# A change to a kernel

A Trainium2 kernel in Tile for eight cores. Each change is traced through the code before it is run; then its result is given, and at the end why.

## The inputs

From the reference program:

~~~python
D_MODEL = 1024
BATCH = 1
SEQ = 256
DEPTH = 2
GRID_W = 64
CTX_LEN = 256
D_FF = 2816
N_MOD = 9
N_BRANCH = 3
FOURIER_GROUPS = 4
FOURIER_CH = 64
RET_HEADS = 6
RET_QK = 32
RET_V = 64
RET_CHUNK = 128
DIFF_HEADS = 6
DIFF_QK = 32
DIFF_V = 64
Q_BLOCK = 128
ROPE_BASE = 10000.0
EPS = 1e-6
F_W = FOURIER_GROUPS * FOURIER_CH
RET_QW = RET_HEADS * RET_QK
RET_VW = RET_HEADS * RET_V
DIFF_QW = DIFF_HEADS * 2 * DIFF_QK
DIFF_VW = DIFF_HEADS * DIFF_V
D_IN = F_W + 2 * RET_QW + 2 * RET_VW + 2 * DIFF_QW + DIFF_VW + N_BRANCH * D_MODEL
kernel_name = "hybrid_fourier_retention_diffattn_dit"
_drawn_inputs = setup_float32
def setup_float32(seed: int = 0) -> dict:
    key = jax.random.key(0)
    ks = jax.random.split(key, 20)
    f32 = jnp.float32
    def nrm(k, shape, scale):
        return jax.random.normal(k, shape, f32) * scale
    base_logit = jnp.log(2.0 ** (5.0 + jnp.arange(RET_HEADS, dtype=f32)) - 1.0)
    return {
        "x": nrm(ks[0], (BATCH, SEQ, D_MODEL), 1.0),
        "c": nrm(ks[1], (BATCH, D_MODEL), 1.0),
        "ctx": nrm(ks[2], (BATCH, CTX_LEN, D_MODEL), 1.0),
        "c_ctx": nrm(ks[3], (D_MODEL,), 1.0),
        "w_ada": nrm(ks[4], (DEPTH, D_MODEL, N_MOD * D_MODEL), 0.5 * D_MODEL ** -0.5),
        "b_ada": nrm(ks[5], (DEPTH, N_MOD * D_MODEL), 0.02),
        "norm_g": 1.0 + nrm(ks[6], (DEPTH, 3, D_MODEL), 0.02),
        "ffn_w1": nrm(ks[7], (DEPTH, 2, D_MODEL, D_FF), D_MODEL ** -0.5),
        "ffn_w3": nrm(ks[8], (DEPTH, 2, D_MODEL, D_FF), D_MODEL ** -0.5),
        "ffn_w2": nrm(ks[9], (DEPTH, 2, D_FF, D_MODEL), D_FF ** -0.5),
        "w_in": nrm(ks[10], (DEPTH, D_MODEL, D_IN), D_MODEL ** -0.5),
        "ret_decay_logit": base_logit + nrm(ks[11], (DEPTH, 2, RET_HEADS), 0.01),
        "diff_lambda": nrm(ks[12], (DEPTH, 4, DIFF_QK), 0.1),
        "diff_subln": 1.0 + nrm(ks[13], (DEPTH, DIFF_V), 0.02),
        "w_branch_f": nrm(ks[14], (DEPTH, F_W, D_MODEL), F_W ** -0.5),
        "w_branch_r": nrm(ks[15], (DEPTH, RET_VW, D_MODEL), RET_VW ** -0.5),
        "w_branch_d": nrm(ks[16], (DEPTH, DIFF_VW, D_MODEL), DIFF_VW ** -0.5),
        "w_out": nrm(ks[17], (DEPTH, D_MODEL, D_MODEL), D_MODEL ** -0.5),
        "final_g": 1.0 + nrm(ks[18], (D_MODEL,), 0.02),
    }
def setup_float32(seed=0):
    import zlib
    import numpy as np
    out = dict(_drawn_inputs(seed))
    spreads = {}
    factors = {'norm_g': 5.538, 'diff_subln': 26.972, 'final_g': 8.547}
    for name, (base, spread) in spreads.items():
        noise = np.random.default_rng([zlib.crc32(name.encode()), seed]).standard_normal(out[name].shape)
        drawn = base * np.exp(spread * noise) if base else spread * noise
        out[name] = jnp.asarray(drawn.astype(out[name].dtype))
    for name, factor in factors.items():
        out[name] = (out[name] * factor).astype(out[name].dtype)
    return out
def setup_inputs():
    return {k: jnp.asarray(v).astype(jnp.bfloat16) for k, v in setup_float32(0).items()}
~~~

## The kernel

This version passes the check below. Parts that the changes do not touch are left out, as marked.

~~~python
import math
import numpy as np
import ml_dtypes
from concourse import mybir, bass
ALL = ("core_a", "core_b", "hbm")
D = 1024
# ... lines 7 to 14 stand in the diff
        "w_branch_f": (None, None, ALL),
        "w_branch_r": (None, None, ALL),
        "w_branch_d": (None, None, ALL),
        "w_out": (None, ALL, None),
    }
def _tables():
    L = 256
    order = np.array([32 * s + 16 * t + q for t in range(2) for s in range(8) for q in range(16)])
    pos = order.astype(np.float64)
    inv_r = 10000.0 ** (-np.arange(0, 32, 2) / 32.0)
    inv_a = 10000.0 ** (-np.arange(0, 16, 2) / 16.0)
    rows = (order // 64).astype(np.float64)
    cols = (order % 64).astype(np.float64)
# ... lines 28 to 40 left out
    big = np.concatenate([tabA, tabB, tabC, delta.reshape(128, 512)], 1).astype(np.float32)
    ang = 2 * np.pi * np.outer(order, order) / L
    cl = np.cos(ang) / 16.0
    sl = -np.sin(ang) / 16.0
    lt = np.stack([cl.reshape(2, 128, L), sl.reshape(2, 128, L)], 0)
    lt = lt.transpose(2, 0, 1, 3).reshape(128, 4 * L)
    angc = 2 * np.pi * np.outer(np.arange(64), np.arange(64)) / 64
    cc, sc = np.cos(angc) / 8.0, np.sin(angc) / 8.0
    cst = np.concatenate(
        [np.concatenate([cc[:, 32 * h:32 * h + 32], sc[:, 32 * h:32 * h + 32]], 1) for h in range(2)], 1
    )
    ident = np.eye(128)
    sel = np.tile(np.eye(16), (8, 1))
# ... lines 54 to 60 stand in the diff
    f16 = mybir.dt.float16
    f32 = mybir.dt.float32
    AF = mybir.ActivationFunctionType
    ALU = mybir.AluOpType
    AX = mybir.AxisListType
    G = [list(range(8))]
    V, S, T, P = nc.vector, nc.scalar, nc.tensor, nc.gpsimd
# ... lines 68 to 77 stand in the diff
    def wdma(out, in_):
        i = nc.sync.dma_start(out=out, in_=in_)
        ins_ = i.ins if hasattr(i, "ins") else i
        if len(chain) >= DEPTH:
            tc.add_manual_dep(ins_, chain[-DEPTH].name,
                              mybir.DependencyInfo(mybir.DependencyClass.Sync, mybir.DependencyReason.DATA),
                              reason="pace weight loads")
        chain.append(ins_)
        return i
    def nm(b):
        uid[0] += 1
        return f"{b}_{uid[0]}"
    with tc.sbuf_pool(name="const", bufs=1) as cp, tc.sbuf_pool(name="wts", bufs=1) as wp, \
            tc.sbuf_pool(name="act", bufs=2) as ap, tc.psum_pool(name="ps", bufs=8) as pp:
        def ps(dt=f32):
            return pp.tile([128, 512 if dt == f32 else 1024], dt, name=nm("ps"), tag="ps")
        def at(shape, dt, tag, bufs=2):
            return ap.tile(shape, dt, name=nm(tag), tag=tag, bufs=bufs)
# ... lines 96 to 116 stand in the diff
        ident = small[:, 0:128]
        blk = small[:, 128:256]
# ... lines 119 to 128 stand in the diff
            w = wp.tile([128, 8, n], bf, name=f"wada{l}_{p}", tag=f"wada{p}" if p in (0, 4) else "wadam", bufs=1 if p in (0, 4) else 2)
            src = ins["w_ada"][l].rearrange("(k p) f -> p k f", p=128)
            if p < 4:
                src = src[:, :, 2048 * p:2048 * (p + 1)][:, :, bass.ds(pid * 256, 256)]
            else:
# ... lines 134 to 153 stand in the diff
            W["ffn", l, f] = (w1, w3, w2)
        def load_mix(l):
            wm = wp.tile([128, 8, 640], bf, name=f"wm{l}", tag="wm", bufs=1)
            src = ins["w_in"][l].rearrange("(k p) f -> p k f", p=128)
            def seg(dst, base, n, total, idx):
                wdma(wm[:, :, dst:dst + n], src[:, :, base:base + total][:, :, bass.ds(idx * n, n)])
# ... lines 160 to 164 left out
            seg(448, 0, 64, 256, pid // 2)
# ... lines 166 to 171 left out
            for w0, n, rows, nme in ((8, 2, 128, "w_branch_f"), (0, 4, 96, "w_branch_r"), (4, 4, 96, "w_branch_d")):
                bsrc = ins[nme][l].rearrange("(r a c) n -> a r c n", a=n, c=16)
                for a in range(n):
                    wdma(wb[0:rows, w0 + a, :], bsrc[a])
            wo = wp.tile([128, D], bf, name=f"wo{l}", tag="wo", bufs=1)
            wdma(wo[:], ins["w_out"][l])
            W["mix", l] = (wm, wg, wb, wo)
        def prep_mix(l):
            wm = W["mix", l][0]
            for k in range(0, 8, 4):
                ks = slice(k, k + 4)
                for (s0, d0, grp, hw) in ((0, 128, 4, 16), (64, 192, 8, 8), (320, 256, 8, 8)):
                    a = wm[:, ks, s0:s0 + grp * hw].rearrange("p k (g h) -> p k g h", h=hw)
                    b = wm[:, ks, d0:d0 + grp * hw].rearrange("p k (g h) -> p k g h", h=hw)
# ... lines 186 to 193 stand in the diff
        tabA, tabB, tabC = big[:, 0:256], big[:, 256:512], big[:, 512:768]
        delta = big[:, 768:1280]
        cst = ct([128, 64], bf, "cst")
        wdma(cst[:], cst_d[:, bass.ds((pid % 2) * 64, 64)])
        wdma(small[:, 400:1424], small_d[:, 400:1424])
        lg_raw = ct([128, 4, 1], bf, "lg_raw")
        wdma(lg_raw[:], ins["ret_decay_logit"].rearrange("l d h -> (l d) h")[:, bass.ds(hd, 1)].partition_broadcast(128))
        lv = ct([128, 256], bf, "lv")
# ... lines 202 to 207 stand in the diff
        load_ffn(1, 0)
# ... lines 209 to 229 stand in the diff
                mods[l, s] = ct([128, 9, 8], f32, f"mods{l}{s}")
        def ada(l, plist):
            np_ = sum(2 if p < 4 else 1 for p in plist)
            pt = ps()
            i = 0
            for p in plist:
                for a in range(2 if p < 4 else 1):
                    for k in range(8):
                        T.matmul(pt[:, 4 * i:4 * i + 4], lhsT=wada[l, p][:, k, 128 * a:128 * a + 128],
                                 rhs=sc[:, k, :], start=(k == 0), stop=(k == 7))
                    i += 1
            mine = at([128, 2 * np_], f32, f"mmine{np_}", 1)
            pv4 = pt[:, 0:4 * np_].rearrange("p (i h s) -> p i h s", h=2, s=2)
            mv = mine[:].rearrange("p (i s) -> p i s", s=2)
            V.tensor_copy(mv, pv4[:, :, 0, :])
            V.tensor_tensor(out=mv, in0=mv, in1=pv4[:, :, 1, :], op=ALU.add)
            every = at([128, 8, 2 * np_], f32, f"mall{np_}", 1)
            with tc.collective(replica_groups=G, shared_outs=[every[:]], sems=1, stream="m") as cc:
                inc = cc.remote_dma_broadcast_einops(every[:], mine[:], remote_sem=cc.sems[0], repeat="R p f -> S p R f")
                cc.wait_inc(cc.sems[0], inc, acquire=[every[:]])
            ev = every[:].rearrange("p r (i s) -> p r i s", s=2)
            bias = bg if l == 0 else bg2
            i = 0
            for p in plist:
                for s in range(2):
                    if p < 4:
                        V.tensor_tensor(
                            out=mods[l, s][:, 2 * p:2 * p + 2, :].rearrange("p j k -> p (j k)").rearrange("p (r a) -> p r a", a=2),
                            in0=ev[:, :, i:i + 2, s],
                            in1=bias[:, 16 * p:16 * p + 16].rearrange("p (r a) -> p r a", a=2), op=ALU.add)
                    else:
                        V.tensor_tensor(out=mods[l, s][:, 8, :], in0=ev[:, :, i, s], in1=bias[:, 64:72], op=ALU.add)
                i += 2 if p < 4 else 1
        Acoef, Gcoef = {}, {}
        def derive_A(l, n):
            for s in range(2):
                a = ct([128, 8], f32, f"A{l}{n}{s}")
# ... lines 267 to 272 stand in the diff
                a = ct([128, 8], f32, f"G{l}{n}{s}")
# ... lines 274 to 287 stand in the diff
        def norm_stats(s, A):
# ... lines 289 to 308 stand in the diff
            w = 512 if hl else 256
            hb = at([128, 512], f16, f"hb{s}", 1)
            hv = hb[:, 0:256].rearrange("p (k t) -> p k t", k=8)
            if hl:
                V.tensor_tensor(out=xn[:], in0=xn[:], in1=bk(B), op=ALU.add)
                V.tensor_copy(hv, xn[:])
                V.tensor_tensor(out=hb[:, 256:512].rearrange("p (k t) -> p k t", k=8), in0=xn[:], in1=hv, op=ALU.subtract)
            else:
                V.tensor_tensor(out=hv, in0=xn[:], in1=bk(B), op=ALU.add)
            hg = at([128, 8, 512], f16, f"hg{s}", 1)
            hgw = hg[:].rearrange("p r w -> p (r w)")[:, 0:8 * w].rearrange("p (r w) -> p r w", r=8)
            with tc.collective(replica_groups=G, shared_outs=[hg[:]], sems=1, stream=STR[s]) as cc:
                inc = cc.remote_dma_broadcast_einops(hgw, hb[:, 0:w], remote_sem=cc.sems[0], repeat="R p f -> S p R f")
                cc.wait_inc(cc.sems[0], inc, acquire=[hg[:]])
            return hgw.rearrange("p r (k t q) -> p k t r q", t=2, q=16)
        def send_y(s, y, hl=False):
            w = 4096 if hl else 2048
            rv = at([128, 4096], f16, f"hg{s}", 1)
            with tc.collective(replica_groups=G, shared_outs=[rv[:]], sems=1, stream=STR[s]) as cc:
                inc = cc.remote_dma_broadcast_einops(
                    rv[:, 0:w], y[:, 0:w], remote_sem=cc.sems[0], rearrange="R (S q) f -> S (R q) f")
                cc.wait_inc(cc.sems[0], inc, acquire=[rv[:]])
            return rv, w
        def residual(s, rvw, l, n):
            rv, w = rvw
            pt = ps()
# ... lines 335 to 343 left out
        def down(s, gs, wsl, hl=False, mid=None):
            y = at([128, 4096], f16, f"y{s}", 1)
            n = len(gs)
            for t in range(2):
                if t == 1 and mid is not None:
                    mid()
                for h in range(2):
                    pt = ps()
# ... lines 352 to 362 left out
        def ffn_up(s, hg, l, f):
            w1, w3, w2 = W["ffn", l, f]
            hl = l == 0 and f == 0
            nk = 16 if hl else 8
            gs, idx = [], []
            for mi, (m0, mw) in enumerate(MT):
# ... lines 369 to 382 left out
                else:
                    V.scalar_tensor_tensor(out=g[0:mw, 0:256], in0=t[0:mw, :], scalar=1.0 / 32, in1=pa[0:mw, 256:512], op0=ALU.mult, op1=ALU.mult)
                    gs.append(g[0:mw, 0:256])
                    idx.append(mi)
            return gs, (lambda i: w2[0:MT[idx[i]][1], idx[i], :]), hl
        z = ct([128, 4], f32, "z")
        za = ct([128, 4], f32, "za")
        lg = ct([128, 4], f32, "lg")
        nlg = ct([128, 4], f32, "nlg")
        lg256 = ct([128, 4], f32, "lg256")
        lam_init = [0.8 - 0.6 * math.exp(-0.3 * l) for l in range(2)]
        lvp = ct([128, 4, 32], f32, "lvp")
        lsum = ct([128, 4], f32, "lsum")
# ... lines 396 to 401 stand in the diff
            S.activation(za[:], za[:], AF.Exp)
            S.activation(za[:], za[:], AF.Ln, bias=1.0)
            V.tensor_scalar(out=lg[:], in0=z[:], scalar1=0.0, scalar2=None, op0=ALU.min)
            V.tensor_tensor(out=lg[:], in0=lg[:], in1=za[:], op=ALU.subtract)
            V.tensor_scalar(out=nlg[:], in0=lg[:], scalar1=-1.0, scalar2=None, op0=ALU.mult)
            V.tensor_scalar(out=lg256[:], in0=lg[:], scalar1=256.0, scalar2=None, op0=ALU.mult)
            lv4 = lv[:].rearrange("p (a b d) -> p a b d", b=2, d=32)
            V.tensor_tensor(out=lvp[:], in0=lv4[:, :, 0, :], in1=lv4[:, :, 1, :], op=ALU.mult)
            V.reduce_sum(lsum[:], lvp[:], axis=AX.X)
            S.activation(lsum[:], lsum[:], AF.Exp)
            l2 = lsum[:].rearrange("p (l a) -> p l a", a=2)
            V.tensor_tensor(out=nlam[:], in0=l2[:, :, 1], in1=l2[:, :, 0], op=ALU.subtract)
# ... lines 414 to 417 left out
        def decay(l):
            f_, b_ = 2 * l, 2 * l + 1
            d = at([128, 4, 256], f32, "D", 1)
            t1 = at([128, 512], f32, "ropeA", 1)
            dx = d[:, 2:4, :].rearrange("p a b -> p (a b)")
            dc = d[:, 0:2, :].rearrange("p a b -> p (a b)")
            V.tensor_scalar(out=t1[:], in0=delta, scalar1=lg[:, f_:f_ + 1], scalar2=None, op0=ALU.mult)
            V.scalar_tensor_tensor(out=t1[:], in0=delta, scalar=nlg[:, b_:b_ + 1], in1=t1[:], op0=ALU.mult, op1=ALU.min)
            S.activation(t1[:], t1[:], AF.Exp)
            V.scalar_tensor_tensor(out=dx, in0=delta, scalar=0.0, in1=t1[:], op0=ALU.is_equal, op1=ALU.add)
            t2 = at([128, 512], f32, "ropeC", 1)
            S.activation(t2[:], delta, AF.Exp, scale=lg[:, f_:f_ + 1], bias=lg256[:, f_:f_ + 1])
            S.activation(dc, delta, AF.Exp, scale=nlg[:, b_:b_ + 1], bias=lg256[:, b_:b_ + 1])
            V.tensor_tensor(out=dc, in0=dc, in1=t2[:], op=ALU.add)
            Dm[l] = d
        SCL = 32.0 ** -0.5
        def project(l, s, hg, kv):
            wm = W["mix", l][0]
            kr, kd, vt = kv
# ... lines 437 to 439 left out
            def proj(dst, col, m, lo=False):
                nk = 16 if (lo and hl) else 8
# ... lines 442 to 447 left out
            res = {}
# ... lines 449 to 458 left out
            if full:
                qa = at([32, 256], f16, f"qa{s}", 1)
                qd = at([128, 2, 256], f16, f"qd{s}", 1)
                res["qa"], res["qd"] = qa, qd
            if s == 0:
# ... lines 464 to 476 left out
                split(kd[:, :, 256:512], tcc[64:128, :])
            else:
                S.activation(kr[0:32, 0:256], pa[32:64, 0:256], AF.Copy, scale=SCL)
                if full:
                    V.tensor_copy(qa[0:32, :], pa[0:32, 0:256])
                    split(qd, pa[64:128, 0:256])
                pc = ps()
                proj(pc[64:128, 0:256], 320, 64, True)
                split(kd[:, :, 0:256], pc[64:128, 0:256])
            if not full:
                return None
            pd = ps()
            proj(pd[:, 0:256], 384, 128)
# ... lines 490 to 498 stand in the diff
            res["X"], res["uT"] = X, uT
            return res
        def gates(l, s, hg):
            wg = W["mix", l][1]
            gt = at([128, 3, 256], f32, f"gt{s}", 1)
            for b in range(3):
                pg = ps()
                for k in range(8):
# ... lines 507 to 516 stand in the diff
            fab = at([128, 128], f16, f"fab{s}", 1)
            S.copy(fab[:], fa[:, 0:128])
            fy = ps()
            n = 0
            for t in range(2):
                for j in range(2):
                    T.matmul(fy[0:32, 0:256], lhsT=fab[:, 64 * t + 32 * j:64 * t + 32 * j + 32],
                             rhs=small[:, LT + 512 * j + 256 * t:LT + 512 * j + 256 * t + 256], start=(n == 0), stop=(n == 3))
# ... lines 525 to 564 stand in the diff
            for t in range(nt):
# ... lines 566 to 577 stand in the diff
                i1 = cc.remote_dma_broadcast_einops(fg[:], fT[:], remote_sem=cc.sems[0], repeat="R (a c) t -> S (R c) a t", sizes={"a": 2, "c": 16})
                i2 = cc.remote_dma_broadcast_einops(og[:], o[:], remote_sem=cc.sems[0], repeat="R (a c) t -> S (R c) a t", sizes={"a": 8, "c": 16})
                cc.wait_inc(cc.sems[0], i1 + i2, acquire=[og[:], fg[:]])
            return og, fg
        def merge(l, s, gt, og, fg):
            wb, wo = W["mix", l][2], W["mix", l][3]
            acc = None
            for b, (w0, n, src, rows) in enumerate(((8, 2, fg, 128), (0, 4, og, 96), (4, 4, og, 96))):
                pm = ps()
                for i in range(n):
                    si = i if b < 2 else 4 + i
                    T.matmul(pm[:, 0:256], lhsT=wb[0:rows, w0 + i, :], rhs=src[0:rows, si, :], start=(i == 0), stop=(i == n - 1))
                V.scalar_tensor_tensor(out=gt[:, b, :], in0=gt[:, b, :], scalar=1.0, in1=pm[:, 0:256], op0=ALU.add, op1=ALU.mult)
            V.tensor_tensor(out=gt[:, 0, :], in0=gt[:, 0, :], in1=gt[:, 1, :], op=ALU.add)
# ... lines 592 to 605 stand in the diff
            u = ffn_up(0, hg[0], l, f)
            residual(1, rv[1], l, n)
            def nrm():
                hg[1] = norm_gather(1, *after)
            rv[0] = down(0, *u, mid=nrm)
# ... lines 611 to 661 stand in the diff
        for k in range(8):
            T.transpose(pt[0:32, 128 * k:128 * k + 128], fb[:, k, :], ident)
        ob = at([32, 1024], bf, "rT0", 1)
        V.tensor_copy(ob[:], pt[0:32, :])
        oa = at([128, 2048], bf, "y0", 1)
        with tc.collective(replica_groups=G, shared_outs=[oa[:]], sems=1, stream="x") as cc:
            inc = cc.remote_dma_broadcast_einops(oa[:], ob[:], remote_sem=cc.sems[0], repeat="R (t q) f -> S (R q) (t f)", sizes={"t": 2, "q": 16})
# ... lines 669 to 672 left out
~~~

## The check

Each version is built for the chip and then run in the instruction-level simulator with its race detector on. The run must end, and the outputs must be finite and agree with the reference within bounds. A version can fail by a data race, a semaphore race, a deadlock, NaN or inf, wrong values, a read of memory that it has not written, or a refusal by the build. The simulator fills memory that was never written with NaN and refuses most reads of bytes that still belong to an earlier tile. Tile gives a tile its slot at its first write; tiles of one tag take their slots in the order in which the code first writes them, while other ready work may be reordered; a deadlock over slots is found when the kernel is built.

## Change 1, to the kernel above

~~~diff
--- before.py
+++ after.py
@@ -7,8 +7,6 @@
 FF = 352
 def input_shard_spec():
     return {
-        "x": (None, ALL, None),
-        "ctx": (None, ALL, None),
         "ffn_w1": (None, None, None, ALL),
         "ffn_w3": (None, None, None, ALL),
         "ffn_w2": (None, None, ALL, None),
@@ -54,7 +52,11 @@
     blk = np.kron(np.eye(2), np.ones((64, 64))) / 64.0
     ones = np.ones((128, 128)) / 1024.0
     small = np.concatenate([ident, blk, ones, sel, lt], 1)
-    return big, small.astype(ml_dtypes.bfloat16), np.concatenate([cst, cst], 0).astype(ml_dtypes.bfloat16)
+    hi = np.float32(np.asarray(1e-6).astype(ml_dtypes.bfloat16))
+    eps = np.ones((2, 384))
+    eps[0, 0:128] = hi
+    eps[1, 0:128] = 1e-6 - float(hi)
+    return eps.astype(ml_dtypes.bfloat16), big, small.astype(ml_dtypes.bfloat16), np.concatenate([cst, cst], 0).astype(ml_dtypes.bfloat16)
 def kernel(tc, ins, outs):
     nc = tc.nc
     bf = mybir.dt.bfloat16
@@ -68,10 +70,11 @@
     out = outs[0]
     pid = nc.partition_id()
     hd = nc.snap(pid % 6) if hasattr(nc, "snap") else pid % 6
-    big_np, small_np, cst_np = _tables()
+    eps_np, big_np, small_np, cst_np = _tables()
     big_d = nc.inline_tensor(big_np, name="tab_big")
     small_d = nc.inline_tensor(small_np, name="tab_small")
     cst_d = nc.inline_tensor(cst_np, name="tab_cst")
+    eps_d = nc.inline_tensor(eps_np, name="tab_eps")
     uid = [0]
     chain = []
     DEPTH = 3
@@ -96,21 +99,20 @@
         def ct(shape, dt, name):
             return cp.tile(shape, dt, name=name)
         i32 = mybir.dt.int32
-        def rsqrt(src, n, tag):
-            m = at([128, n], f32, tag + "m", 1)
+        def rsqrt(m, n, tag):
             y = at([128, n], f32, tag + "y", 1)
             a = at([128, n], f32, tag + "a", 1)
-            V.tensor_scalar(out=m[:], in0=src, scalar1=1e-6, scalar2=None, op0=ALU.add)
-            V.tensor_scalar(out=a[:].bitcast(i32), in0=m[:].bitcast(i32), scalar1=1, scalar2=None, op0=ALU.arith_shift_right)
-            V.tensor_scalar(out=y[:].bitcast(i32), in0=a[:].bitcast(i32), scalar1=-1.0, scalar2=float(0x5F375A86), op0=ALU.mult, op1=ALU.add)
-            for _ in range(2):
-                V.tensor_tensor(out=a[:], in0=y[:], in1=y[:], op=ALU.mult)
-                V.scalar_tensor_tensor(out=a[:], in0=a[:], scalar=-0.5, in1=m[:], op0=ALU.mult, op1=ALU.mult)
-                V.scalar_tensor_tensor(out=y[:], in0=a[:], scalar=1.5, in1=y[:], op0=ALU.add, op1=ALU.mult)
+            V.tensor_scalar(out=y[:].bitcast(i32), in0=m.bitcast(i32), scalar1=-0.5, scalar2=float(0x5F375A86), op0=ALU.mult, op1=ALU.add)
+            V.tensor_tensor(out=a[:], in0=y[:], in1=y[:], op=ALU.mult)
+            V.tensor_tensor(out=a[:], in0=a[:], in1=m, op=ALU.mult)
+            V.scalar_tensor_tensor(out=a[:], in0=a[:], scalar=-10.0 / 3.0, in1=a[:], op0=ALU.add, op1=ALU.mult)
+            V.scalar_tensor_tensor(out=y[:], in0=a[:], scalar=5.0, in1=y[:], op0=ALU.add, op1=ALU.mult)
             return y
         rowsA = ct([128, 128], bf, "rowsA")
-        rowsB = ct([88, 128], bf, "rowsB")
+        rowsB = ct([72, 128], bf, "rowsB")
+        rowsC = ct([16, 128], bf, "rowsC")
         small = ct([128, 1424], bf, "small")
+        epst = ct([2, 384], bf, "epst")
         ident16 = ct([128, 128], f16, "ident16")
         xs = ct([32, 1024], bf, "xs_in")
         cs_ = ct([32, 1024], bf, "cs_in")
@@ -119,10 +121,6 @@
         ones = small[:, 256:384]
         sel = small[:, 384:400]
         LT = 400
-        nc.sync.dma_start(out=rowsB[72:80, :], in_=ins["c"].rearrange("o (t p) -> (o t) p", p=128))
-        nc.sync.dma_start(out=rowsB[80:88, :], in_=ins["c_ctx"].rearrange("(t p) -> t p", p=128))
-        nc.sync.dma_start(out=rowsB[0:72, :], in_=ins["b_ada"][1].rearrange("(t p) -> t p", p=128))
-        nc.scalar.dma_start(out=small[:, 0:400], in_=small_d[:, 0:400])
         wada = {}
         def load_ada(l, p):
             n = 256 if p < 4 else 128
@@ -134,20 +132,27 @@
                 src = src[:, :, 8192:9216][:, :, bass.ds(pid * 128, 128)]
             wdma(w[:], src)
             wada[l, p] = w
+        nc.sync.dma_start(out=rowsC[0:8, :], in_=ins["c"].rearrange("o (t p) -> (o t) p", p=128))
+        nc.sync.dma_start(out=rowsC[8:16, :], in_=ins["c_ctx"].rearrange("(t p) -> t p", p=128))
+        load_ada(0, 0)
+        nc.scalar.dma_start(out=small[:, 0:400], in_=small_d[:, 0:400])
+        raw = {}
+        for s, nme in ((1, "ctx"), (0, "x")):
+            raw[s] = at([128, 2, 1024], bf, f"y{s}", 1)
+            src = ins[nme][0].rearrange("(s t q) f -> t s q f", t=2, q=16)
+            for t in range(2):
+                nc.scalar.dma_start(out=raw[s][:, t, :], in_=src[t])
+        nc.sync.dma_start(out=rowsA[0:72, :], in_=ins["b_ada"][0].rearrange("(t p) -> t p", p=128))
+        nc.sync.dma_start(out=rowsA[72:120, :], in_=ins["norm_g"].rearrange("l n (t p) -> (l n t) p", p=128))
+        nc.sync.dma_start(out=rowsA[120:128, :], in_=ins["final_g"].rearrange("(t p) -> t p", p=128))
         V.tensor_copy(ident16[:], ident)
-        load_ada(0, 0)
-        nc.scalar.dma_start(out=xs[:], in_=ins["x"][0])
-        nc.scalar.dma_start(out=cs_[:], in_=ins["ctx"][0])
-        nc.scalar.dma_start(out=rowsA[0:72, :], in_=ins["b_ada"][0].rearrange("(t p) -> t p", p=128))
-        nc.scalar.dma_start(out=rowsA[72:120, :], in_=ins["norm_g"].rearrange("l n (t p) -> (l n t) p", p=128))
-        nc.scalar.dma_start(out=rowsA[120:128, :], in_=ins["final_g"].rearrange("(t p) -> t p", p=128))
         W = {}
         def load_ffn(l, f):
             w1 = wp.tile([128, 8, FF], bf, name=f"w1_{l}{f}", tag="w1", bufs=3)
             w3 = wp.tile([128, 8, FF], bf, name=f"w3_{l}{f}", tag="w3", bufs=3)
             w2 = wp.tile([128, 3, D], bf, name=f"w2_{l}{f}", tag="w2", bufs=3)
-            for w, nme in ((w1, "ffn_w1"), (w3, "ffn_w3")):
-                for k in (0, 4):
+            for k in (0, 4):
+                for w, nme in ((w1, "ffn_w1"), (w3, "ffn_w3")):
                     wdma(w[:, k:k + 4, :], ins[nme][l, f][128 * k:128 * k + 512].rearrange("(k p) f -> p k f", p=128))
             for i, r in ((0, 128), (1, 128), (2, 96)):
                 wdma(w2[0:r, i, :], ins["ffn_w2"][l, f][128 * i:128 * i + r, :])
@@ -186,8 +191,12 @@
                     for o in range(2):
                         S.copy(b[:, :, o::2, :], a[:, :, 1 - o::2, :])
         load_ffn(0, 0)
-        for p in range(1, 5):
-            load_ada(0, p)
+        load_ada(0, 1)
+        load_ada(0, 2)
+        wdma(xs[:], ins["x"][0][bass.ds(pid * 32, 32), :])
+        wdma(cs_[:], ins["ctx"][0][bass.ds(pid * 32, 32), :])
+        wdma(epst[:], eps_d[:])
+        wdma(rowsB[:], ins["b_ada"][1].rearrange("(t p) -> t p", p=128))
         load_mix(0)
         big = ct([128, 1280], f32, "big")
         wdma(big[:], big_d[:])
@@ -202,6 +211,8 @@
         wdma(lv[:], ins["diff_lambda"].rearrange("l a d -> (l a d)").partition_broadcast(128))
         sub_raw = ct([128, 2], bf, "sub_raw")
         wdma(sub_raw[64:128, :], ins["diff_subln"].rearrange("l v -> v l"))
+        load_ada(0, 3)
+        load_ada(0, 4)
         load_ffn(0, 1)
         for p in range(5):
             load_ada(1, p)
@@ -209,21 +220,25 @@
         load_mix(1)
         load_ffn(1, 1)
         bg = ct([128, 128], f32, "bg")
-        bg2 = ct([128, 88], f32, "bg2")
+        bg2 = ct([128, 72], f32, "bg2")
+        cT = ct([128, 16], f32, "cT")
         pt = ps(bf)
-        T.transpose(pt[:, 0:88], rowsB[:], ident[0:88, 0:88])
-        V.tensor_copy(bg2[:], pt[:, 0:88])
-        pt = ps(bf)
-        T.transpose(pt[:, 0:128], rowsA[:], ident)
-        V.tensor_copy(bg[:], pt[:, 0:128])
+        T.transpose(pt[:, 0:16], rowsC[:], ident[0:16, 0:16])
+        V.tensor_copy(cT[:], pt[:, 0:16])
         th = ct([128, 16], f32, "th_c")
-        S.activation(th[:], bg2[:, 72:88], AF.Tanh, scale=0.5)
-        V.scalar_tensor_tensor(out=th[:], in0=th[:], scalar=1.0, in1=bg2[:, 72:88], op0=ALU.add, op1=ALU.mult)
+        S.activation(th[:], cT[:], AF.Tanh, scale=0.5)
+        V.scalar_tensor_tensor(out=th[:], in0=th[:], scalar=1.0, in1=cT[:], op0=ALU.add, op1=ALU.mult)
         V.tensor_scalar(out=th[:], in0=th[:], scalar1=0.5, scalar2=None, op0=ALU.mult)
         sc = ct([128, 8, 4], f16, "sc")
         thv = th[:].rearrange("p (s k) -> p k s", s=2)
         V.tensor_copy(sc[:, :, 0:2], thv)
         V.tensor_tensor(out=sc[:, :, 2:4], in0=thv, in1=sc[:, :, 0:2], op=ALU.subtract)
+        fg_s = ct([128, 8], f32, "fg_s")
+        def small_params():
+            pt = ps(bf)
+            T.transpose(pt[:, 0:128], rowsA[:], ident)
+            V.tensor_copy(bg[:], pt[:, 0:128])
+            V.tensor_scalar(out=fg_s[:], in0=bg[:, 120:128], scalar1=0.375, scalar2=None, op0=ALU.mult)
         mods = {}
         for l in range(2):
             for s in range(2):
@@ -267,6 +282,8 @@
                 off = 72 + (l * 3 + n) * 8
                 V.scalar_tensor_tensor(out=a[:], in0=mods[l, s][:, 3 * n + 1, :], scalar=1.0, in1=bg[:, off:off + 8],
                                        op0=ALU.add, op1=ALU.mult)
+                if l + n > 0:
+                    V.tensor_scalar(out=a[:], in0=a[:], scalar1=0.375, scalar2=None, op0=ALU.mult)
                 Acoef[l, n, s] = (a[:], mods[l, s][:, 3 * n, :])
         def derive_G(l, n):
             for s in range(2):
@@ -274,14 +291,53 @@
                 V.tensor_scalar(out=a[:], in0=mods[l, s][:, 3 * n + 2, :], scalar1=0.5 if n == 1 else 8.0, scalar2=None, op0=ALU.mult)
                 Gcoef[l, n, s] = a[:]
         STR = ["x", "c"]
-        xT = []
-        for s, src in enumerate((xs, cs_)):
-            pt = ps(bf)
-            for k in range(8):
-                T.transpose(pt[:, 32 * k:32 * k + 32], src[:, 128 * k:128 * k + 128], ident[0:32, 0:32])
-            t = ct([128, 8, 32], f32, f"xT{s}")
-            V.tensor_copy(t[:].rearrange("p k t -> p (k t)"), pt[:, 0:256])
-            xT.append(t)
+        xT = [ct([128, 8, 32], f32, f"xT{s}") for s in range(2)]
+        def own_rows():
+            for s, src in enumerate((xs, cs_)):
+                pt = ps(bf)
+                for k in range(8):
+                    T.transpose(pt[:, 32 * k:32 * k + 32], src[:, 128 * k:128 * k + 128], ident[0:32, 0:32])
+                V.tensor_copy(xT[s][:].rearrange("p k t -> p (k t)"), pt[:, 0:256])
+        def first_stats(s):
+            ss = at([128, 2], f32, f"ss{s}", 1)
+            for t in range(2):
+                junk = at([128, 1024], bf, "rT0" if t == 0 else "aT0", 1)
+                if t == 0:
+                    S.activation(junk[:], raw[s][:, t, :], AF.Square, accum_out=ss[:, t:t + 1])
+                else:
+                    V.scalar_tensor_tensor(out=junk[:], in0=raw[s][:, t, :], scalar=1.0, in1=raw[s][:, t, :], op0=ALU.mult, op1=ALU.mult,
+                                           accum_out=ss[:, t:t + 1])
+            V.tensor_scalar(out=ss[:], in0=ss[:], scalar1=1.0 / 1024, scalar2=1e-6, op0=ALU.mult, op1=ALU.add)
+            r = rsqrt(ss[:], 2, f"r0{s}")
+            V.tensor_scalar(out=r[:], in0=r[:], scalar1=0.375, scalar2=None, op0=ALU.mult)
+            dgs = []
+            for t in range(2):
+                dg = at([128, 2, 128], f16, f"dg{s}", 2)
+                V.tensor_scalar(out=dg[:, 0, :], in0=ident, scalar1=r[:, t:t + 1], scalar2=None, op0=ALU.mult)
+                V.scalar_tensor_tensor(out=dg[:, 1, :], in0=ident, scalar=r[:, t:t + 1], in1=dg[:, 0, :], op0=ALU.mult, op1=ALU.subtract)
+                dgs.append(dg)
+            return dgs
+        def first_h(s, dg):
+            A, B = Acoef[0, 0, s]
+            hg = at([128, 8, 512], f16, f"hg{s}", 1)
+            hv = hg[:].rearrange("p r (j t) -> p (r j) t", j=2)
+            for kk in range(4):
+                pt = ps()
+                for k in (2 * kk, 2 * kk + 1):
+                    for t in range(2):
+                        for j in range(2):
+                            o = 256 * (k % 2) + 128 * t
+                            T.matmul(pt[:, o:o + 128], lhsT=raw[s][:, t, 128 * k:128 * k + 128], rhs=dg[t][:, j, :], start=(j == 0), stop=(j == 1))
+                for k in (2 * kk, 2 * kk + 1):
+                    src = pt[:, 256 * (k % 2):256 * (k % 2) + 256]
+                    t32 = at([128, 256], f32, f"ft{s}", 2)
+                    S.activation(t32[:], src, AF.Identity, scale=A[:, k:k + 1], bias=B[:, k:k + 1])
+                    if k % 2 == 0:
+                        V.tensor_copy(hv[:, k, :], t32[:])
+                    else:
+                        S.copy(hv[:, k, :], t32[:])
+                    V.tensor_tensor(out=hv[:, 8 + k, :], in0=t32[:], in1=hv[:, k, :], op=ALU.subtract)
+            return hv
         def bk(ap_):
             return ap_.unsqueeze(2).to_broadcast([128, 8, 32])
         stat = {}
@@ -289,20 +345,16 @@
             sq = at([128, 8, 32], bf, f"sq{s}", 1)
             S.activation(sq[:], xT[s][:], AF.Square)
             xa = at([128, 8, 32], f32, f"xn{s}", 1)
-            if A is not None:
-                V.tensor_tensor(out=xa[:], in0=xT[s][:], in1=bk(A), op=ALU.mult)
+            V.tensor_tensor(out=xa[:], in0=xT[s][:], in1=bk(A), op=ALU.mult)
             pt = ps()
+            T.matmul(pt[:, 0:32], lhsT=epst[:, 0:128], rhs=epst[:, 128:160], start=True, stop=False)
             for k in range(8):
-                T.matmul(pt[:, 0:32], lhsT=ones, rhs=sq[:, k, :], start=(k == 0), stop=(k == 7))
+                T.matmul(pt[:, 0:32], lhsT=ones, rhs=sq[:, k, :], start=False, stop=(k == 7))
             r = rsqrt(pt[:, 0:32], 32, f"rq{s}")
             return xa, r
-        def norm_gather(s, l, n, pre=None):
+        def norm_gather(s, l, n):
             A, B = Acoef[l, n, s]
-            if pre is None:
-                xa, r = norm_stats(s, A)
-            else:
-                xa, r = pre
-                V.tensor_tensor(out=xa[:], in0=xT[s][:], in1=bk(A), op=ALU.mult)
+            xa, r = norm_stats(s, A)
             xn = at([128, 8, 32], f32, f"gy{s}", 1)
             V.tensor_tensor(out=xn[:], in0=xa[:], in1=r[:].unsqueeze(1).to_broadcast([128, 8, 32]), op=ALU.mult)
             hl = l == 0 and n < 2
@@ -396,6 +448,9 @@
         nlam = ct([128, 2], f32, "nlam")
         subl = ct([128, 2], f32, "subl")
         def aux():
+            pt = ps(bf)
+            T.transpose(pt[:, 0:72], rowsB[:], ident[0:72, 0:72])
+            V.tensor_copy(bg2[:], pt[:, 0:72])
             V.tensor_copy(z[:], lg_raw[:].rearrange("p a o -> p (a o)"))
             V.tensor_scalar(out=za[:], in0=z[:], scalar1=-1.0, scalar2=None, op0=ALU.mult)
             V.tensor_tensor(out=za[:], in0=za[:], in1=z[:], op=ALU.min)
@@ -490,9 +545,9 @@
             X = at([128, 256], f32, f"X{s}", 1)
             gh = at([64, 256], f32, f"gh{s}", 1)
             S.activation(X[0:64, :], pd[0:64, 0:256], AF.Tanh, scale=0.5)
-            S.activation(gh[:], pd[0:64, 0:256], AF.Copy, scale=0.5)
+            S.activation(gh[:], pd[0:64, 0:256], AF.Copy, scale=0.1875)
             V.scalar_tensor_tensor(out=X[0:64, :], in0=X[0:64, :], scalar=1.0, in1=gh[:], op0=ALU.add, op1=ALU.mult)
-            V.memset(X[64:128, :], 1.0)
+            V.memset(X[64:128, :], 0.375)
             V.tensor_scalar(out=X[64:128, :], in0=X[64:128, :], scalar1=subl[64:128, l:l + 1], scalar2=None, op0=ALU.mult)
             uT = at([128, 256], f16, f"uT{s}", 1)
             V.tensor_copy(uT[64:128, :], pd[64:128, 0:256])
@@ -507,10 +562,8 @@
                     T.matmul(pg[:, 0:256], lhsT=wg[:, k, b, :], rhs=hg[:, k], start=(k == 0), stop=(k == 7))
                 S.activation(gt[:, b, :], pg[:, 0:256], AF.Tanh, scale=0.5)
             return gt
-        def heads(l, s, res, kv):
-            kr, kd, vt = kv
-            qa, qd, X, uT = res["qa"], res["qd"], res["X"], res["uT"]
-            nt = 4 if s == 0 else 2
+        def fourier(s, res):
+            uT = res["uT"]
             fa = ps()
             for t in range(2):
                 T.matmul(fa[:, 64 * t:64 * t + 64], lhsT=uT[64:128, 128 * t:128 * t + 128], rhs=cst[64:128, :], start=True, stop=True)
@@ -525,40 +578,74 @@
                     n += 1
             fT = at([32, 256], f16, f"fT{s}", 1)
             S.copy(fT[:], fy[0:32, 0:256])
-            aT = at([128, nt, 256], f16, f"aT{s}", 1)
+            res["fT"] = fT
+        def scores(l, s, res, kv):
+            kr, kd, vt = kv
+            qa, qd = res["qa"], res["qd"]
+            nt = 4 if s == 0 else 2
             nk = 128 * nt
-            for qt in range(2):
-                pr = at([128, 2, nk], f16, f"pr{s}", 1)
-                mx = at([128, 2], f32, f"mx{s}", 2)
-                sm = at([128, 2], f32, f"sm{s}", 2)
-                pss = []
+            mx = at([128, 4], f32, f"mx{s}", 1)
+            sm = at([128, 4], f32, f"sm{s}", 1)
+            pairs = ((0, 0), (1, 0), (0, 1)) if l == 0 else ((0, 0),)
+            prs = [at([128, 2, nk], f16, f"pr{s}", 2) for _ in range(2)]
+            if nt == 2:
+                banks = [ps(), ps()]
+                dst = [[banks[m][:, 256 * qt:256 * qt + 256] for m in range(2)] for qt in range(2)]
+            else:
+                dst = [[ps()[:], ps()[:]] for _ in range(2)]
+            def score(qt, m):
+                p0 = 64 + 32 * m
+                for i, (qi, ki) in enumerate(pairs):
+                    T.matmul(dst[qt][m], lhsT=qd[p0:p0 + 32, qi, 128 * qt:128 * qt + 128], rhs=kd[p0:p0 + 32, ki, 0:nk],
+                             start=(i == 0), stop=(i == len(pairs) - 1), tile_position=(p0, 0))
+            def soft(qt):
+                c = 2 * qt
                 for m in range(2):
-                    p0 = 64 + 32 * m
-                    sp = ps()
-                    pairs = ((0, 0), (1, 0), (0, 1)) if l == 0 else ((0, 0),)
-                    for i, (qi, ki) in enumerate(pairs):
-                        T.matmul(sp[:, 0:nk], lhsT=qd[p0:p0 + 32, qi, 128 * qt:128 * qt + 128], rhs=kd[p0:p0 + 32, ki, 0:nk],
-                                 start=(i == 0), stop=(i == len(pairs) - 1), tile_position=(p0, 0))
-                    V.reduce_max(mx[:, m:m + 1], sp[:, 0:nk], axis=AX.X)
-                    pss.append(sp)
+                    S.activation(prs[qt][:, m, :], dst[qt][m], AF.Exp, scale=SCL, bias=mx[:, c + m:c + m + 1], accum_out=sm[:, c + m:c + m + 1])
+            if nt == 2:
+                for m in range(2):
+                    for qt in range(2):
+                        score(qt, m)
+                    V.reduce_max(mx[:, m::2], banks[m][:].rearrange("p (m k) -> p m k", m=2), axis=AX.X)
                 V.tensor_scalar(out=mx[:], in0=mx[:], scalar1=-SCL, scalar2=None, op0=ALU.mult)
-                for m in range(2):
-                    S.activation(pr[:, m, :], pss[m][:, 0:nk], AF.Exp, scale=SCL, bias=mx[:, m:m + 1], accum_out=sm[:, m:m + 1])
-                V.reciprocal(sm[:], sm[:])
-                V.tensor_scalar(out=sm[:, 1:2], in0=sm[:, 1:2], scalar1=nlam[:, l:l + 1], scalar2=None, op0=ALU.mult)
-                a = at([128, nk], f16, f"a{s}", 2)
-                V.tensor_scalar(out=pr[:, 0, :], in0=pr[:, 0, :], scalar1=sm[:, 0:1], scalar2=None, op0=ALU.mult)
-                V.scalar_tensor_tensor(out=a[:], in0=pr[:, 1, :], scalar=sm[:, 1:2], in1=pr[:, 0, :], op0=ALU.mult, op1=ALU.add)
-                tp = ps(f16)
-                for t in range(nt):
-                    T.transpose(tp[:, 128 * t:128 * t + 128], a[:, 128 * t:128 * t + 128], ident16[:])
-                S.copy(aT[:, :, 128 * qt:128 * qt + 128], tp[:, 0:nk].rearrange("p (t q) -> p t q", q=128))
+                soft(0)
+                soft(1)
+            else:
+                for qt in range(2):
+                    c = 2 * qt
+                    for m in range(2):
+                        score(qt, m)
+                        V.reduce_max(mx[:, c + m:c + m + 1], dst[qt][m], axis=AX.X)
+                    V.tensor_scalar(out=mx[:, c:c + 2], in0=mx[:, c:c + 2], scalar1=-SCL, scalar2=None, op0=ALU.mult)
+                    soft(qt)
             rT = at([128, nt, 256], bf, f"rT{s}", 1)
             d = Dm[l]
-            for t in range(nt):
+            for t in range(0, nt, 2):
                 rp = ps()
-                T.matmul(rp[:, 0:256], lhsT=kr[0:32, 128 * t:128 * t + 128], rhs=qa[0:32, :], start=True, stop=True)
-                V.tensor_tensor(out=rT[:, t, :], in0=rp[:, 0:256], in1=d[:, (4 - nt) + t, :], op=ALU.mult)
+                for u in (0, 1):
+                    T.matmul(rp[:, 256 * u:256 * u + 256], lhsT=kr[0:32, 128 * (t + u):128 * (t + u) + 128], rhs=qa[0:32, :], start=True, stop=True)
+                V.tensor_tensor(out=rT[:, t:t + 2, :], in0=rp[:].rearrange("p (a b) -> p a b", a=2), in1=d[:, (4 - nt) + t:(6 - nt) + t, :], op=ALU.mult)
+            res["prs"], res["sm"], res["rT"] = prs, sm, rT
+        def weigh(l, s, res):
+            nt = 4 if s == 0 else 2
+            prs, sm = res["prs"], res["sm"]
+            aT = at([128, nt, 256], f16, f"aT{s}", 1)
+            for qt in range(2):
+                c = 2 * qt
+                V.reciprocal(sm[:, c:c + 2], sm[:, c:c + 2])
+                dg = at([128, 2, 128], f16, f"dg{s}", 2)
+                V.tensor_scalar(out=dg[:, 0, :], in0=ident16[:], scalar1=sm[:, c:c + 1], scalar2=None, op0=ALU.mult)
+                V.tensor_scalar(out=dg[:, 1, :], in0=ident16[:], scalar1=sm[:, c + 1:c + 2], scalar2=nlam[:, l:l + 1], op0=ALU.mult, op1=ALU.mult)
+                tp = ps()
+                for t in range(nt):
+                    for m in range(2):
+                        T.matmul(tp[:, 128 * t:128 * t + 128], lhsT=prs[qt][:, m, 128 * t:128 * t + 128], rhs=dg[:, m, :], start=(m == 0), stop=(m == 1))
+                S.copy(aT[:, :, 128 * qt:128 * qt + 128], tp[:, 0:128 * nt].rearrange("p (t q) -> p t q", q=128))
+            res["aT"] = aT
+        def values(s, res, kv):
+            vt = kv[2]
+            nt = 4 if s == 0 else 2
+            rT, aT = res["rT"], res["aT"]
             po = ps()
             for t in range(nt):
                 T.matmul(po[0:64, 0:256], lhsT=vt[:, t, 0:64], rhs=rT[:, t, :], start=(t == 0), stop=(t == nt - 1))
@@ -566,12 +653,16 @@
                 T.matmul(po[64:128, 0:256], lhsT=vt[:, t, 64:128], rhs=aT[:, t, :], start=(t == 0), stop=(t == nt - 1))
             sq = at([128, 256], bf, f"osq{s}", 1)
             S.activation(sq[:], po[:, 0:256], AF.Square)
+            res["po"], res["sq"] = po, sq
+        def readout(s, res):
+            po, X, fT = res["po"], res["X"], res["fT"]
             pq = ps()
-            T.matmul(pq[:, 0:256], lhsT=blk, rhs=sq[:], start=True, stop=True)
+            T.matmul(pq[:, 0:256], lhsT=epst[:, 0:128], rhs=epst[:, 128:384], start=True, stop=False)
+            T.matmul(pq[:, 0:256], lhsT=blk, rhs=res["sq"][:], start=False, stop=True)
+            V.tensor_tensor(out=X[:], in0=X[:], in1=po[:, 0:256], op=ALU.mult)
             rs = rsqrt(pq[:, 0:256], 256, "ro")
-            V.tensor_tensor(out=rs[:], in0=rs[:], in1=X[:], op=ALU.mult)
             o = at([128, 256], f16, f"o{s}", 1)
-            V.tensor_tensor(out=o[:], in0=rs[:], in1=po[:, 0:256], op=ALU.mult)
+            V.tensor_tensor(out=o[:], in0=rs[:], in1=X[:], op=ALU.mult)
             og = at([128, 8, 256], f16, f"y{s}", 1)
             fg = at([128, 2, 256], f16, f"fgx{s}", 1)
             with tc.collective(replica_groups=G, shared_outs=[og[:], fg[:]], sems=1, stream=STR[s]) as cc:
@@ -592,14 +683,17 @@
             mx = at([128, 256], f16, f"mixd{s}", 1)
             V.tensor_tensor(out=mx[:], in0=gt[:, 0, :], in1=gt[:, 2, :], op=ALU.add)
             return down(s, [mx[:]], lambda i: wo[:])
-        pre = [norm_stats(i, None) for i in (0, 1)]
+        hg, rv = {}, {}
+        dgc = first_stats(1)
+        small_params()
         ada(0, [0])
         derive_A(0, 0)
-        hg, rv = {}, {}
-        for s in (1, 0):
-            hg[s] = norm_gather(s, 0, 0, pre[s])
-        def pair(l, f, n, after, mid=None):
+        hg[1] = first_h(1, dgc)
+        dgx = first_stats(0)
+        def pair(l, f, n, after, mid=None, xh=None):
             u = ffn_up(1, hg[1], l, f)
+            if xh is not None:
+                hg[0] = xh()
             rv[1] = down(1, *u)
             if mid is not None:
                 mid()
@@ -611,51 +705,64 @@
             residual(0, rv[0], l, n)
             hg[0] = norm_gather(0, *after)
         def ada_rest():
-            ada(0, [1, 2, 3, 4])
+            ada(0, [1, 2])
             derive_G(0, 0)
             derive_A(0, 1)
             derive_G(0, 1)
-            derive_A(0, 2)
-            derive_G(0, 2)
+            own_rows()
             aux()
             decay(0)
             prep_mix(0)
-        def ada_next():
-            ada(1, [0, 1, 2, 3, 4])
-            for n in range(3):
-                derive_A(1, n)
-                derive_G(1, n)
-            decay(1)
         def kv_tiles():
             return (at([32, 512], f16, "kr", 1), at([128, 2, 512], f16, "kd", 1), at([128, 4, 128], f16, "vt", 1))
-        pair(0, 0, 0, (0, 1), ada_rest)
+        pair(0, 0, 0, (0, 1), ada_rest, lambda: first_h(0, dgx))
         kv = kv_tiles()
         r, gt, og = {}, {}, {}
         r[1] = project(0, 1, hg[1], kv)
-        og[1] = heads(0, 1, r[1], kv)
+        ada(0, [3, 4])
+        derive_A(0, 2)
+        derive_G(0, 2)
+        scores(0, 1, r[1], kv)
+        fourier(1, r[1])
         r[0] = project(0, 0, hg[0], kv)
+        weigh(0, 1, r[1])
+        values(1, r[1], kv)
+        scores(0, 0, r[0], kv)
         gt[1] = gates(0, 1, hg[1])
-        og[0] = heads(0, 0, r[0], kv)
+        og[1] = readout(1, r[1])
+        fourier(0, r[0])
+        ada(1, [0, 1, 2])
         gt[0] = gates(0, 0, hg[0])
+        weigh(0, 0, r[0])
+        values(0, r[0], kv)
+        og[0] = readout(0, r[0])
         rv[1] = merge(0, 1, gt[1], *og[1])
         rv[0] = merge(0, 0, gt[0], *og[0])
+        ada(1, [3, 4])
+        for n in range(3):
+            derive_A(1, n)
+            derive_G(1, n)
         residual(1, rv[1], 0, 1)
         hg[1] = norm_gather(1, 0, 2)
         residual(0, rv[0], 0, 1)
         hg[0] = norm_gather(0, 0, 2)
-        pair(0, 1, 2, (1, 0), ada_next)
+        pair(0, 1, 2, (1, 0), lambda: decay(1))
         pair(1, 0, 0, (1, 1), lambda: prep_mix(1))
         kv = kv_tiles()
         project(1, 1, hg[1], kv)
         r = project(1, 0, hg[0], kv)
-        og = heads(1, 0, r, kv)
+        scores(1, 0, r, kv)
+        fourier(0, r)
         gt = gates(1, 0, hg[0])
+        weigh(1, 0, r)
+        values(0, r, kv)
+        og = readout(0, r)
         rv = merge(1, 0, gt, *og)
         residual(0, rv, 1, 1)
         h = norm_gather(0, 1, 2)
         u = ffn_up(0, h, 1, 1)
         residual(0, down(0, *u), 1, 2)
-        xn, rr = norm_stats(0, bg[:, 120:128])
+        xn, rr = norm_stats(0, fg_s[:])
         fb = at([128, 8, 32], bf, "fb", 1)
         V.tensor_tensor(out=fb[:], in0=xn[:], in1=rr[:].unsqueeze(1).to_broadcast([128, 8, 32]), op=ALU.mult)
         pt = ps(bf)
~~~

### Trace

1. The diff in order, facts only.
- Shard spec: `x` and `ctx` leave it, so each core gets all 256 rows.
- `_tables`: adds `eps` [2,384] as `tab_eps`.
- `rsqrt`: takes `m` itself, possibly in PSUM; one third-order step with no shift.
- Const tiles: `rowsB` is 72 rows, `rowsC` [16,128] and `epst` [2,384] are new.
- Loads: raw rows go into tags `y0`/`y1`; `wada` (0,3) and (0,4) load later; `xs`/`cs_` by `bass.ds(pid * 32, 32)`; w1/w3 halves interleaved.
- `small_params`, `fg_s`, the 0.375 factor in `derive_A`; `own_rows`, `first_stats`, `first_h` (tags `rT0`, `aT0`, `dg`, `hg`, `ft`).
- `norm_stats`: an epsilon matmul joins the group.
- `project`: constants 0.1875 and 0.375.
- `heads` splits into `fourier`, `scores`, `weigh`, `values`, `readout`; `pr` has 2 bufs.
- Main: `ada` calls are split and the stages interleaved.

2. Does `rsqrt` still give 1/sqrt(m)? With u = m·y², the lines form `a = (u - 10/3)·u`, then `y·(a + 5)` = y(u² − 10u/3 + 5). At u = 1 this is 8/3·y, so 0.375 is owed. Users: `norm_stats` through `A` (`if l + n > 0`) and `fg_s`; `first_stats` multiplies `r` by 0.375 and `first_h` uses the unscaled (0,0) coefficient; `readout` uses X, whose halves carry 0.1875 = 0.5·0.375 and the 0.375 memset. Each user has the factor exactly once, and the shift B is untouched.

3. Is the seed accurate enough? The integer bits are read as a number, times −0.5 plus the magic in fp32; rounding is some 64 units in about 1.06e9, negligible. A seed error near 3.4% gives about 2.5·0.034³ ≈ 1e-4, below bf16 resolution. Every instruction has at most one PSUM input: `in0=a, in1=m`, then `in0=a, in1=a` in SBUF. The Trainium skill's PSUM page allows one PSUM tensor input per VectorE instruction and reads at element alignment. Legal.

4. Does epsilon survive its move? Row 0 holds hi, row 1 the rest, both times ones in columns 128:384: the sum is 1e-6 in every output cell. In `norm_stats` the epsilon matmul has `start=True` over 32 columns, then eight with `start=False`, the last with stop. `readout` does the same over 256. The write covers all 128 partitions, so the later adds land on set bits. The K=2 matmul uses row group 0, which the K=128 ones also need, so they are not disjoint row tiles, and one TensorE queue completes matmuls in program order. `epst` is loaded whole before either.

5. First hidden state. `raw[s][:, t, :]` gets src[t], 8·16 = 128 rows: partition 16s+q is token 32s+16t+q. `first_h` multiplies raw [128 tokens, 128 features] by a diagonal, giving features on partitions and tokens in columns 128t + 16s + q, the `order` of `_tables`. k=0: columns 0..255 of the bank; k=1: 256..511; kk=3 the same for k=6,7. Each (k,t) pair is a closed start/stop group, so the next `start=True` clears only bits that nobody needs. hv index k is high, 8+k low, matching the 16-step contraction in `ffn_up`; index 15 is r=7, j=1. bf16 against f16 operands also occurs in `ada` (wada with `sc`).

6. Sums of squares: column 0 by ScalarE `accum_out`, column 1 by VectorE `accum_out` on a `scalar_tensor_tensor`. Both go to an fp32 tile. The Trainium skill does not say by which operation that VectorE form folds; a plain sum is needed. The squares go to bf16 junk, but the accumulator is fp32. This stays a residual doubt about the builder rather than a fault.

7. Slot lives. `raw[1]` in `y1` is last read in `first_h(1)`, before `down(1)` writes `y1`; `raw[0]` is last read in `xh()`, before `down(0)`. `dg0` holds two tiles until `first_h(0)`; `weigh` writes that tag later. `hg1` is freed by `ffn_up(1)` before `send_y` takes it. Tags `rT0`/`aT0` turn over in code order.

8. Do the moved `wada` loads deadlock? `wadam` has 2 slots: (0,1),(0,2) fill them; (0,3) waits for `ada(0,[1,2])`, in `ada_rest`. That needs `load_ffn(0,0)`, `rowsB`, `lg_raw`, `lv`, `sub_raw`, `wm` and the big tables, all earlier in the paced chain. Then (1,1) takes (0,2)'s slot, and (1,2) waits for `ada(0,[3,4])`, which follows `project(0,1)` and whose weights (0,3) and (0,4) precede it. (1,3) waits for `ada(1,[0,1,2])`, whose three weights precede it. `load_mix(1)` waits for layer 0's merges, which need nothing behind it. No cycle.

9. Mods before use: `ada(0,[0])` fills rows 0,1 for `derive_A(0,0)`; [1,2] fill 2..5 for G0, A1, G1; [3,4] fill 6..8 for A2, G2. For layer 1 the derive loop runs after both calls. `bg` is written in `small_params` before `ada(0,[0])`; `bg2` in `aux` before `ada(1,...)`. `own_rows` runs in `ada_rest`, before `residual(1)`.

10. Scores and banks. For nt=2, `banks[m]` holds both qt halves, so one bank sees only row tile (64+32m, 0); the PSUM page warns that different row tiles may not share a bank concurrently. The two m use different banks. Group qt=0 has stopped when qt=1 clears the bits, and data stays. `mx[:, m::2]` gets columns m and m+2 = 2qt+m. For nt=4 each (qt,m) has a full bank of 512. `rp` holds two closed groups, compared with D rows 0:2, 2:4 (nt=4) or 2:4 (nt=2).

11. `weigh`: prs[qt]ᵀ against diag(1/sum) and diag(nlam/sum), summed over m, gives the transposed weighted map directly, as the removed transpose did. `prs` has two live tiles in two slots. `po` stays in PSUM until `readout`; meanwhile four score banks and the `rp`/`pg` tiles cycle through the other seven, each released without needing `readout`. No slot cycle.

12. Shared `kv`: `project(0,0)` now precedes `values(1)`, but printed writes for s=0 go to `kd` 256:512, for s=1 to 0:256, while `scores(0,1)` reads 0:256. The `vt` writes are in left-out lines; the read orders are tracked in any case.

13. Space: `pr` +3 KiB, `a` −3 KiB, `dg` +2, `epst` and `rowsC` about 1, old `m` tiles over −1: net about 2 KiB against a total that cannot be formed here.

14. Weighing: no step reached a fault. Riskiest is the dropped Newton scaling, closed by the 0.375 found once on each path; next the shared score bank, closed by `banks[m]`. Remaining doubts are the VectorE `accum_out` and unseen space. The forecast is that the version runs and agrees with the reference.

Verdict before the run: it passes the check (chance of passing: 78 in 100).

### Result

The version passed the check.

## Why change 1 passed

A near version read memory that it had not written, or went out of bounds:

~~~text
concourse.bass_interp.WorkerFailure: Worker process crashed during simulation: 1 (exit code 1), 3 (exit code 1), 4 (exit code 1), 5 (exit code 1), 8 (exit code 1)
Worker 1 raised RuntimeError: Attempt to read data for sbuf tensor bg_277 (id: 51) accessed memory that's uninitialized
(The other workers' errors are in this exception's `raised`, and on stderr.)
~~~

From that version to this one (the hunks that bear on the fault; one other is left out):

~~~diff
--- before.py
+++ after.py
@@ -678,6 +686,6 @@
         hg, rv = {}, {}
         dgc = first_stats(1)
+        small_params()
         ada(0, [0])
-        small_params()
         derive_A(0, 0)
         hg[1] = first_h(1, dgc)
~~~

The easiest place to break was the new home of `bg`. The change moves the transpose of `rowsA` and `V.tensor_copy(bg[:], pt[:, 0:128])` out of straight-line code into `small_params()`, while `ada` still reads `bias = bg if l == 0 else bg2` when it fills `mods`. Tile orders a read only behind a write already traced, so the call must be written before the first `ada(0, ...)`. In the passing version `small_params()` stands directly above `ada(0, [0])`.

The near version had those two calls the other way round, and its run stopped with a read of `bg_277` as uninitialized: the bias adds of `ada(0, [0])` preceded the only write. The rule comes from the message and the code's order. The other hunk of the difference is not printed; the printed error names `bg` alone, and the swapped calls account for it.

`bg2` is safe the same way: `aux()` writes it inside `ada_rest`, before `ada(1, [0, 1, 2])`. The other risks close too: 8/3 times 0.375 is 1 on every `rsqrt` path, and each score bank holds one row tile in the passing version.

On a chip. No chip run of this version is shown, and a pass in the simulator leaves that open.

The trace in hindsight. The forecast was right. Step 9 decided it: "`bg` is written in `small_params` before `ada(0,[0])`", the very order the near version lacked.

Step 8 holds at "(1,2) waits for `ada(0,[3,4])`": with (0,4) on its own tag, the `wadam` order is (0,1), (0,2), (0,3), (1,1), (1,2), so (1,2) takes the slot of (0,3), which is read there. "(1,3) waits for `ada(1,[0,1,2])`" holds as well, through the slot of (1,1). 

The run settles the `accum_out` fold of step 6 and the unsummed space of step 13. Step 12 rested on the left-out `vt` writes.

To carry over. When straight-line setup becomes a function called later, check that each call stands in the code before the first reader of every tile it writes, here `bg` in `ada`.
